# A change to a kernel

A Trainium2 kernel in raw Bass. Each change is traced through the code before it is run; then its result is given, and at the end why.

## The inputs

From the reference program:

~~~python
D_MODEL = 1024
BATCH = 1
SEQ = 512
DEPTH = 2
N_MIXERS = 4
D_FF = 2816
NORM_EPS = 1e-6
N_SUBLAYERS = 3
N_ADA = 3 * N_SUBLAYERS
POOL_WINDOWS = (2, 4, 8, 16)
POOL_GROUP = D_MODEL // len(POOL_WINDOWS)
POOL_MAX_W = max(POOL_WINDOWS)
FOX_HEADS = 16
FOX_HEAD_DIM = D_MODEL // FOX_HEADS
FOX_BLOCK = 128
S5_GROUP = 16
S5_GROUPS = D_MODEL // S5_GROUP
S5_STATE = 64
S5_DT_MIN = 1e-3
S5_DT_MAX = 1e-1
CONV_WIDTH = 3
LAYERS_PER_MIXER = tuple(len(range(m, DEPTH, N_MIXERS)) for m in range(N_MIXERS))
HEAD_DIM = 64
A_HEADS = 8
B_HEADS = 4
DILATED_CONFIGS = ((128, 1), (512, 4), (2048, 16))
MAX_WINDOW = 2048
Q_BLOCK = 128
A_WIDTH = A_HEADS * HEAD_DIM
B_QK_WIDTH = B_HEADS * 2 * HEAD_DIM
B_V_WIDTH = B_HEADS * 2 * HEAD_DIM
ATTN_IN = 3 * A_WIDTH + 2 * B_QK_WIDTH + B_V_WIDTH
ATTN_OUT = A_WIDTH + B_V_WIDTH
ATTN_SPLITS = (A_WIDTH, 2 * A_WIDTH, 3 * A_WIDTH, 3 * A_WIDTH + B_QK_WIDTH, 3 * A_WIDTH + 2 * B_QK_WIDTH)
LRU_WIDTH = D_MODEL
LRU_BLOCKS = 8
def setup_inputs(seed=0):
    out = dict(first_inputs(seed))
    for name, value in second_inputs(seed + 1).items():
        if name != "x":
            out[name + "_2"] = value
    return out
def setup_inputs(seed=0):
    import zlib
    import numpy as np
    out = dict(_drawn_inputs(seed))
    spreads = {}
    factors = {'norm_g': 3.893,
     'pool_scale': 3.228,
     'fox_q_gain': 8.0,
     'fox_k_gain': 8.0,
     'attn_norm_2': 3.626,
     'a_q_norm_2': 32.708,
     'a_k_norm_2': 40.372,
     'b_q_norm_2': 7.292,
     'b_k_norm_2': 7.352,
     'b_sub_norm_2': 157.857,
     'b_lam_q1_2': 32.448,
     'b_lam_k1_2': 200.0,
     'rec_norm_2': 20.439,
     'rec_conv_b_2': 13.783,
     'rec_gate_a_b_2': 58.646,
     'rec_gate_x_b_2': 57.278,
     'ffn_norm_2': 18.45,
     'ffn_conv_b_2': 31.924}
    for name, (base, spread) in spreads.items():
        noise = np.random.default_rng([zlib.crc32(name.encode()), seed]).standard_normal(out[name].shape)
        drawn = base * np.exp(spread * noise) if base else spread * noise
        out[name] = __import__('jax').numpy.asarray(drawn.astype(out[name].dtype))
    for name, factor in factors.items():
        out[name] = (out[name] * factor).astype(out[name].dtype)
    return out
~~~

## The kernel

This version passes the check below. Parts that the changes do not touch are left out, as marked.

~~~python
from contextlib import ExitStack, nullcontext
import numpy as np
import concourse.bass as bass
from concourse import mybir
F32, F32R, BF16, I32 = mybir.dt.float32, mybir.dt.float32r, mybir.dt.bfloat16, mybir.dt.int32
ALU = mybir.AluOpType
ACT = mybir.ActivationFunctionType
S, D, KT = 512, 1024, 8
DFF, FFN2 = 2816, 3072
NSUB = 6
ADA = 3 * D
EPS = 1e-6
# ... lines 13 to 19 left out
BLOCKS = [(kt, qt) for kt in range(4) for qt in range(kt, 4)]
# ... lines 21 to 29 left out
SUM_SLOT = 3
# ... lines 31 to 38 left out
_COLS = [("adab", NSUB * 24), ("ng", NSUB * KT), ("cond", KT), ("pscale", KT), ("attn_norm", KT), ("rec_norm", KT),
# ... lines 40 to 56 left out
def cols(h):
    return slice(0, S) if h is None else slice(HALF * h, HALF * h + HALF)
# ... lines 59 to 124 left out
    for st, after in zip(plan, plan[1:] + [None]):
# ... lines 126 to 129 left out
def build(nc, A, out, upto=None):
    plan, NCH = make_plan(upto)
    ctx = ExitStack()
    with ctx:
# ... lines 134 to 152 left out
        with ExitStack() as temps:
            WK = sb("WK", [128, 4, S], F32, temps)
            SG = sb("SG", [128, 2, S], F32, temps)
            PR = sb("PR", [128, 2, S], F32, temps)
# ... lines 157 to 159 left out
        TBa = sb("TBa", [128, 2, 1280])
        TBb = sb("TBb", [128, 1280])
        par = sb("par", [128, NCOL])
        ident = sb("ident", [128, 128])
# ... lines 164 to 170 left out
        st4 = sb("st4", [128, 6, 4])
# ... lines 172 to 175 left out
        Z = sb("Z", [128, 4, 4])
        rz = sb("rz", [128, 4, 4])
# ... lines 178 to 180 left out
        QB = arena[:, 0:4096].rearrange("p (k t) -> p k t", k=KT)
        KB = arena[:, 4096:8192].rearrange("p (k t) -> p k t", k=KT)
        VB = arena[:, 8192:12288].rearrange("p (k c) -> p k c", k=4)
        XIN = QB.rearrange("p k t -> p (k t)").rearrange("p (a c) -> p a c", a=4)
# ... lines 185 to 188 left out
        ada_tiles = [acc[:, 1, 1024:2048], acc[:, 1, 2048:3072], piece[:, 0:1024]]
        accf = acc[:, :, :].rearrange("p a c -> p (a c)")
        SP_ = accf[:, 0:5120].rearrange("p (s c) -> p s c", s=4)
        OT = accf[:, 5120:6144].rearrange("p (s q w) -> p s q w", s=2, q=4)
        OT_flat = lambda pair: OT[:, pair % 2, :, :].rearrange("p q w -> p (q w)")
        TB = [TBb[:, :], piece[:, 0:1280], TBa[:, 0, :], TBa[:, 1, :]]
        SQ_JUNK = piece[:, 1280:1536].bitcast(BF16).rearrange("p (q w) -> p q w", q=4)
        ZT = arena[:, 0:4096].rearrange("p (a c) -> p a c", a=4)
        acc_tiles = acc[:, :, :].rearrange("p a c -> p (a c)").rearrange("p (k t) -> p k t", k=12)
        spare_tiles = piece[:, :].rearrange("p (k t) -> p k t", k=3)
        def lru_r(t):
            o = (4096 if t < 4 else 10240) + 512 * (t % 4)
            return arena[:, o:o + 512]
        def lru_i(t):
            return acc_tiles[:, t, :]
        def lru_t(t):
            if t >= 6:
                return bands[:, 512 * (t % 2):512 * (t % 2) + 512]
            return (SG, PR, HT)[t // 2][:, t % 2, :]
        def lru_a(t):
            return arena[:, 512 * (t - 2):512 * (t - 2) + 512] if 2 <= t < 6 else spare_tiles[:, t % 2, :]
        XOUT = acc_tiles[:, 0:8, :].rearrange("p k t -> p (k t)").rearrange("p (a c) -> p a c", a=4)
        lru_x = spare_tiles[:, 2, :]
        def gelu_at(i):
            return acc_tiles[:, 8:12, :] if i == 0 else WK[:, :, :]
        PS = [ctx.enter_context(nc.psum_tensor(f"PS{i}", [128, 4, 512], F32)) for i in range(2)]
        def plain(fox, i):
            return fox or i >= COMBINED
        def tile_of(fox, i):
            return i if fox else SECOND[i]
        def before(pair, a, b):
            n = min(max(pair - PAIRS, 0), COMBINED)
            return a * (pair - n) + b * n
        def t_rounds(fox, i):
# ... lines 223 to 228 stand in the diff
        raw_full = [sem(f"raw_full{r}") for r in range(RING)]
        ada0_in = [sem(f"ada0_in{i}") for i in range(8)]
        ada_in = [sem(f"ada_in{i}") for i in range(ADA_RING)]
        bias_in = [sem(f"bias_in{i}") for i in range(4)]
        hi_done, lo_done, chunk_used, bank_free = (sem(n) for n in (
            "hi_done", "lo_done", "chunk_used", "bank_free"))
        ident_in, cond_in, mods_in, rest_in, bands_in = (sem(n) for n in (
            "ident_in", "cond_in", "mods_in", "rest_in", "bands_in"))
        x_in = [sem(f"x_in{i}") for i in range(2)]
        ones_done, identb_done, bonesr_done, first_squares, x_copied, root_kept = (sem(n) for n in (
            "ones_done", "identb_done", "bonesr_done", "first_squares", "x_copied", "root_kept"))
        x_copied_vec, x_copied_late = (sem(n) for n in ("x_copied_vec", "x_copied_late"))
        cond_act, cond_wide, cond_done, ada0_step, ada_step = (sem(n) for n in (
            "cond_act", "cond_wide", "cond_done", "ada0_step", "ada_step"))
        xt_done, x_ready, sq_ready, sq_added, sq_used, mean_ready = (sem(n) for n in (
            "xt_done", "x_ready", "sq_ready", "sq_added", "sq_used", "mean_ready"))
        tile_done = sem("tile_done")
        seed_ready, root_ready, rb_ready = (sem(n) for n in (
            "seed_ready", "root_ready", "rb_ready"))
        ht_done, hh_done, h_ready, vec_step, act_step = (sem(n) for n in (
            "ht_done", "hh_done", "h_ready", "vec_step", "act_step"))
        gate_act, act_hi, a_ready, conv_base, tap_done, prod = (sem(n) for n in (
            "gate_act", "act_hi", "a_ready", "conv_base", "tap_done", "prod"))
        qk_square, qk_stat, qk_var, qk_root, qk_done, v_half = (sem(n) for n in (
            "qk_square", "qk_stat", "qk_var", "qk_root", "qk_done", "v_half"))
        qk_hi, qk_lo, f_read, f_wide = (sem(n) for n in ("qk_hi", "qk_lo", "f_read", "f_wide"))
        f_neg, f_exp, f_log, cum_done, cum_out = (sem(n) for n in (
            "f_neg", "f_exp", "f_log", "cum_done", "cum_out"))
        score_done, s_ready, p_ready, tr_done, pt_act, pt_vec = (sem(n) for n in (
            "score_done", "s_ready", "p_ready", "tr_done", "pt_act", "pt_vec"))
        pv_done, pv_read, sub_normed, o_turned, o_hi, o_ready = (sem(n) for n in (
            "pv_done", "pv_read", "sub_normed", "o_turned", "o_hi", "o_ready"))
        bias_masked, rz_ready, combined, sub_summed, rz_spread, rz_copied = (sem(n) for n in (
            "bias_masked", "rz_ready", "combined", "sub_summed", "rz_spread", "rz_copied"))
# ... lines 263 to 281 left out
        def root_bank(ps, h):
            return ps[:, 2 + h, 0:HALF] if h is not None else ps[:, 2:4, 0:HALF]
        def P(name, i=0, n=1):
            c = COL[name] + i
            return par[:, c:c + n]
        def attn_scales(fox):
            return [0, 0, 1, 1] if fox else [2, 3, 4, 5]
        def qk_dst(fox, i):
            if fox:
                return (QB if i < 2 else KB)[:, 4 * (i % 2):4 * (i % 2) + 4, :]
            return (QB if i % 2 == 0 else KB)[:, 4 * (i // 2):4 * (i // 2) + 4, :]
        block = ctx.enter_context(nc.Block())
        @block.sync
        def _(sp):
            x_rows = A["x"].rearrange("b (a p) c -> p (b a) c", p=128)
            nmod = COL["cond"]
            sp.dma_start(P("cond", 0, KT), A["params"][:, nmod:nmod + KT]).then_inc(cond_in, 16)
            sp.dma_start(ident[:, :], A["ident"]).then_inc(ident_in, 16)
# ... lines 300 to 302 left out
            def load(c, slot):
                sp.dma_start(raw[:, slot, :], A["stream"][c, :, :]).then_inc(raw_full[slot], 16)
# ... lines 305 to 344 left out
        def _(pl):
# ... lines 346 to 356 left out
            for st in plan:
                if st["kind"] == "attend":
                    if st["fox"]:
                        pl.wait_ge(rest_in, 48)
                        pl.wait_ge(cum_done, 1)
                        for qt in range(4):
                            pl.dma_start(negcum[:, SEG[qt]:SEG[qt + 1]], HT[0:HEADS, 0, 0:128 * (qt + 1)]).then_inc(cum_out, 16)
                        pl.wait_ge(cum_out, 64)
                    for i in range(PAIRS):
# ... lines 366 to 370 left out
                        for u in range(2):
                            h, slot = 2 * tile_of(st["fox"], i) + u, 2 * (pair % 2) + u
                            if st["fox"]:
                                pl.dma_start(TB[slot], negcum[h:h + 1, :].broadcast_to((128, SEG[4]))).then_inc(bias_in[slot], 16)
                            else:
                                table = h if h < 8 else 8 + (h - 8) // 2
                                pl.dma_start(TB[slot], A["alibi"][table, :, :]).then_inc(bias_in[slot], 16)
                        for u in range(2) if st["fox"] else ():
                            slot = 2 * (pair % 2) + u
                            pl.wait_ge(bias_in[slot], 16 * (i // 2 + 1))
                            for qt in range(4):
                                diagonal = TB[slot][:, SEG[qt + 1] - 128:SEG[qt + 1]]
# ... lines 383 to 409 left out
        def _(act):
# ... lines 411 to 426 left out
            F(P("cond", 0, KT), P("cond", 0, KT), ACT.Silu).then_inc(cond_act, 1)
            act.wait_ge(ones_done, 1)
            F(st4[:, 5, :], ones[:, 0:4], ACT.Abs_reciprocal_sqrt)
            act.wait_ge(ident_in, 16)
            F(identb[:, :], ident[:, :], ACT.Copy).then_inc(identb_done, 1)
# ... lines 432 to 441 left out
            def first_square(a, i):
                F(WK[:, a, :] if i == 0 else (WK[:, 2, :], SH0)[a], XIN[:, a, 512 * i:512 * i + 512], ACT.Square,
                  accum_out=st4[:, 3 + i, a:a + 1]).then_inc(first_squares, 1)
            def square(nm, k, h=None):
# ... lines 446 to 452 left out
                slot = (i - 1) % 3 if i >= 1 and k else SUM_SLOT
                F(WK[:, slot, cols(h)], X[:, k, cols(h)], ACT.Square).then_inc(sq_ready, 1)
            def seed(nm, h):
                act.wait_ge(mean_ready, norm_at(nm, h))
                a = slice(2 * h, 2 * h + 2) if nm["n"] else slice(0, 4)
                F(st4[:, 1, a], st4[:, 0, a], ACT.Abs_reciprocal_sqrt).then_inc(seed_ready, 1)
# ... lines 459 to 498 left out
            def pair_exp(pair, i, rounds):
                n = 0
                for rnd, qts in enumerate(ROUNDS):
                    for u in range(2):
                        for qt in qts:
# ... lines 504 to 506 left out
                            slot = 2 * (pair % 2) + u
                            act.wait_ge(s_ready, 8 * pair + n)
                            if n == 1 and pair >= 2:
                                act.wait_ge(rz_ready, pair - 1)
                            seg = SP_[:, slot, SEG[qt]:SEG[qt + 1]]
                            F(seg, seg, ACT.Exp, bias=NM[:, slot, qt:qt + 1], scale=-1.0,
                              accum_out=Z[:, slot, qt:qt + 1]).then_inc(p_ready, 1)
            def turned_copies(pair, i, fox, g):
# ... lines 515 to 517 left out
                for r, (bank, mine) in enumerate(t_rounds(fox, i)):
                    n = min(4, 10 * (1 + plain(fox, i)) - m)
                    if mine:
                        act.wait_ge(tr_done, before(pair, 5, 3) + r + 1)
                        F(PTS[:, m:m + n, :], attend_bank(bank, g)[:, 0:128 * n], ACT.Copy).then_inc(pt_act, 1)
                    m += n
            def hidden_group(st, e, g, c_end, cv, j, dt, it):
# ... lines 525 to 543 left out
                F(dst, PR[:, :, :], ACT.Copy).then_inc(act_hi, 1)
            for st in plan:
# ... lines 546 to 625 left out
                elif kind == "attproj":
# ... lines 627 to 629 left out
                    for i in range(4):
# ... lines 631 to 651 left out
                        for p in range(2):
# ... lines 653 to 656 left out
                            F(PR[:, :, :], SG[:, :, :], ACT.Abs_reciprocal_sqrt).then_inc(qk_root, 1)
# ... lines 658 to 673 left out
                elif kind == "attend":
                    p0, fox = st["a"] // 2, st["fox"]
                    for i in range(2, PAIRS + 2):
                        if i < PAIRS:
                            pair_exp(p0 + i, i, (0,))
                        if plain(fox, i - 2):
# ... lines 680 to 682 left out
                            F(OT_flat(p0 + i - 2), attend_bank(7, g), ACT.Copy).then_inc(rz_copied, 1)
                        if i < PAIRS:
                            pair_exp(p0 + i, i, (1,))
                        if 4 <= i < 4 + COMBINED and not fox:
                            act.wait_ge(o_turned, i - 4 + 1)
                            F(HH[:, SECOND[i - 4], :], attend_bank(TURN_BANK, g), ACT.Copy, scale=gains[:, 6:7]).then_inc(o_hi, 1)
# ... lines 689 to 694 left out
                        if plain(fox, i - 2):
                            F(HH[:, tile_of(fox, i - 2), :], OT_flat(b), ACT.Copy).then_inc(o_hi, 1)
                        else:
# ... lines 698 to 701 left out
                            for qt in range(4):
                                F(SQ_JUNK[:, qt, :], OT[:, b % 2, qt, :], ACT.Square, accum_out=SZ[:, b % 2, qt:qt + 1])\
                                    .then_inc(sub_summed, 1)
                elif kind == "rec":
# ... lines 706 to 727 left out
                    def sigmoids(t0, half):
                        for t in (t0, t0 + 1):
                            ps, b = PS[(g0 + half) % 2], 2 * (t % 2)
                            F(lru_r(t), ps[:, b, :], ACT.Sigmoid, bias=P("gbias", 2 * t)).then_inc(gates_done, 1)
                            F(lru_i(t), ps[:, b + 1, :], ACT.Sigmoid, bias=P("gbias", 2 * t + 1)).then_inc(gates_done, 1)
# ... lines 733 to 812 left out
        def _(dve):
# ... lines 814 to 837 left out
            def log1p_half(w, e, z, p):
                link(TS(z, e, 2.0, None, ALU.add))
                link(nc.vector.reciprocal(z, z))
# ... lines 841 to 848 left out
            def late_constants():
                dve.wait_ge(rest_in, 48)
                link(TS(sp4[:, 0, :], P("aparam", 0, KT), -1.0, None, ALU.mult))
                link(TS(sp4[:, 6, :], sp4[:, 0, :], 0.0, None, ALU.max))
                TT(sp4[:, 0, :], sp4[:, 0, :], P("aparam", 0, KT), ALU.min).then_inc(sp_neg, 1)
                link(nc.vector.tensor_tensor_reduce(WK[:, 0, 0:64], P("lam", 0, 64), P("lam", 64, 64), 1.0, 0.0,
                                                    ALU.mult, ALU.add, lam[:, 0:1]))
                nc.vector.tensor_tensor_reduce(WK[:, 0, 64:128], P("lam", 128, 64), P("lam", 192, 64), 1.0, 0.0,
                                               ALU.mult, ALU.add, lam[:, 1:2]).then_inc(lam_dot, 1)
                for i, (nm, f) in enumerate([("fq", 0.125), ("fk", 1.0), ("aq", 0.125), ("ak", 1.0), ("bq", 0.125),
                                             ("bk", 1.0), ("bsub", 1.0 - 0.2)]):
                    TS(gains[:, i:i + 1], P(nm), f, None, ALU.mult)
# ... lines 861 to 883 left out
            def ada0_done(k):
                dve.wait_ge(ada0_step, 2 * k + 2)
                shift, scale = mod[:, 0, k:k + 1], mod[:, 0, 8 + k:9 + k]
                TT(shift, shift, P("adab", k), ALU.add)
                link(STT(scale, scale, scale0[:, k:k + 1], P("ng", k), ALU.add, ALU.mult))
            def first_square(a, i):
                junk = (SG if i == 0 else PR)[:, a % 2, :]
                src = XIN[:, a, 512 * i:512 * i + 512]
                nc.vector.tensor_tensor_reduce(junk, src, src, 1.0, 0.0, ALU.mult, ALU.add,
                                               st4[:, 3 + i, a:a + 1]).then_inc(first_squares, 1)
            def first_mean(nm):
                dve.wait_ge(first_squares, 8)
                link(TT(st4[:, 0, :], st4[:, 3, :], st4[:, 4, :], ALU.add))
                TS(st4[:, 0, :], st4[:, 0, :], 1.0 / D, EPS, ALU.mult, ALU.add).then_inc(mean_ready, 1)
# ... lines 898 to 924 left out
            def norm_mean(nm, h):
                dve.wait_ge(sq_used, norm_at(nm, h) - 1)
                a, ps = slice(2 * h, 2 * h + 2), PS[nm["g"] % 2]
                TS(st4[:, 0, a], ps[:, 2 + h, STAT + a.start:STAT + a.stop], 1.0 / D, EPS, ALU.mult, ALU.add)\
                    .then_inc(mean_ready, 1)
            def norm_root(nm, h):
                a = slice(2 * h, 2 * h + 2) if nm["n"] else slice(0, 4)
                v, y, t_ = st4[:, 0, a], st4[:, 1, a], st4[:, 2, a]
# ... lines 933 to 936 left out
            def h_scale(nm, j):
                (k, h), s = h_parts(nm)[j], nm["s"]
                gain = mod[:, s, 8 + k:9 + k] if s is not None else P(nm["gain"], nm["gcol"] + k)
# ... lines 940 to 1004 left out
            def modulation(s):
                lo = 16 if s == 0 else 0
                link(TT(mod[:, s, lo:24], mod[:, s, lo:24], P("adab", 24 * s + lo, 24 - lo), ALU.add))
                if s:
                    link(STT(mod[:, s, 8:16], mod[:, s, 8:16], 1.0, P("ng", KT * s, KT), ALU.add, ALU.mult))
# ... lines 1010 to 1012 left out
                if s == 1:
                    link(TT(gate, gate, P("pscale", 0, KT), ALU.mult))
# ... lines 1015 to 1024 left out
                    if by_chunk:
                        dve.wait_ge(chunk_used, c + n)
                    else:
                        dve.wait_ge(tile_done, st["td"] + n)
                    x, p = X[:, k, cols(h)], PS[g % 2][:, k - 4, cols(h)]
                    if gate is None:
                        ins = TT(x, p, x, ALU.add)
                    else:
                        ins = STT(x, p, gate[:, k:k + 1], x, ALU.mult, ALU.add)
                    ins.then_inc(bank_free if k == 7 and h != 0 else x_ready, 1)
                for t in range(st["full"]):
                    split_until(c + chunks_to(nt, t) + RING - 1)
                    add_x(4 + t)
                    for k in (1, 2, 3, 4) if t == 0 else (4 + t,):
                        add_square(nm, k)
                norm_head(nm, add_x)
            def pair_scores(pair, i, fox, g, rounds):
                if 0 in rounds and i >= 2:
                    dve.wait_ge(tr_done, before(pair - 1, 5, 3))
                for rnd, qts in enumerate(ROUNDS):
                    for u in range(2) if rnd in rounds else ():
                        slot = 2 * (pair % 2) + u
                        if rnd == 0 and fox:
                            dve.wait_ge(bias_masked, 2 * pair + u + 1)
                        elif rnd == 0:
                            dve.wait_ge(bias_in[slot], 16 * (4 + i // 2 + 1))
                        dve.wait_ge(score_done, 6 * pair + 2 * rnd + u + 1)
                        for qt in qts:
                            w, o = 128 * (qt + 1), (128 if qt == 2 else 0)
                            nc.vector.tensor_tensor_reduce(
                                SP_[:, slot, SEG[qt]:SEG[qt + 1]], attend_bank(u + 2 * (rnd == 1), g)[:, o:o + w],
                                TB[slot][:, SEG[qt]:SEG[qt + 1]], -1.0, 3e38,
                                ALU.add, ALU.min, NM[:, slot, qt:qt + 1]).then_inc(s_ready, 1)
            def pair_sums(pair, i, fox):
# ... lines 1059 to 1065 stand in the diff
                TT(rz[:, slot + 1, :], rz[:, slot + 1, :], Z[:, slot, :], ALU.mult).then_inc(rz_ready, 1)
                dve.wait_ge(rz_ready, pair + 1)
                for qt in (3, 2, 1, 0):
                    first, second = (SP_[:, slot + u, SEG[qt]:SEG[qt + 1]] for u in range(2))
                    STT(first, second, rz[:, slot + 1, qt:qt + 1], first, ALU.mult, ALU.add).then_inc(combined, 1)
            def turned_copies(pair, i, fox, g):
                if pair >= 1:
                    dve.wait_ge(pv_done, pair)
                m = 0
                for r, (bank, on_act) in enumerate(t_rounds(fox, i)):
                    n = min(4, 10 * (1 + plain(fox, i)) - m)
                    if not on_act:
                        dve.wait_ge(tr_done, before(pair, 5, 3) + r + 1)
                        nc.vector.tensor_copy(PTS[:, m:m + n, :], attend_bank(bank, g)[:, 0:128 * n]).then_inc(pt_vec, 1)
                    m += n
            def hidden_group(st, e, g, cv, j, dt, it):
                dve.wait_ge(a_ready, e + 1 + it * 2)
                if st["conv"] is None:
                    dve.wait_ge(gate_act, e + 1 + it * 2)
                    TT(PR[:, :, :], SG[:, :, :], PS[g % 2][:, 2:4, :], ALU.mult).then_inc(bank_free, 1)
                else:
                    for tap in (1, 0):
                        sh = 2 - tap
                        for t in range(4):
                            col = COL["ffnconv"] + ((st["conv"] * 12 + j) * 4 + t) * 4 + tap
                            w = par[:, col:col + 1] if isinstance(it, int) else par[:, bass.ds(it * 32 + col, 1)]
                            dve.wait_ge(conv_base if tap else tap_done, 4 * cv + t + 1 + it * 8)
                            y = WK[:, t, sh:S]
                            ins = STT(y, PS[g % 2][:, t, 0:S - sh], w, y, ALU.mult, ALU.add)
                            if tap:
                                ins.then_inc(tap_done, 1)
                            elif t == 3:
                                ins.then_inc(bank_free, 1)
                    dve.wait_ge(gate_act, e + 1 + it * 2)
                    TT(PR[:, :, :], SG[:, :, :], WK[:, 2:4, :], ALU.mult).then_inc(prod, 1)
# ... lines 1101 to 1103 left out
                TT(dst, PR[:, :, :], hi.bitcast(F32), ALU.subtract).then_inc(a_ready, 1)
            for st in plan:
                kind, c, g = st["kind"], st["c"], st["g"]
                if kind == "start":
# ... lines 1108 to 1118 left out
                    link(TS(scale0[:, :], P("adab", KT, KT), 1.0, None, ALU.add))
# ... lines 1120 to 1236 left out
                elif kind == "attproj":
                    for i in range(4):
                        c += 4
                        if st["fox"] and i == 0:
# ... lines 1241 to 1247 left out
                            m, p, mn = accf[0:HEADS, 5120:5632], SG[0:HEADS, 0, :], PR[0:HEADS, 0, :]
                            link(TS(mn, PS[(g + 1) % 2][0:HEADS, 0, :], P("bf")[0:HEADS, :], None, ALU.add))
# ... lines 1250 to 1258 left out
                            nc.vector.tensor_tensor_scan(HT[0:HEADS, 0, :], ones[0:HEADS, 0:1].broadcast_to((HEADS, S)), p,
# ... lines 1260 to 1267 left out
                        for p in range(2):
# ... lines 1269 to 1272 left out
                            y, t = PR[:, :, :], WK[:, 2 * p:2 * p + 2, :]
# ... lines 1274 to 1298 left out
                elif kind == "attend":
                    p0, fox = st["a"] // 2, st["fox"]
                    for i in range(2, PAIRS + 2):
# ... lines 1302 to 1311 left out
                        if plain(fox, i - 2):
                            o = OT_flat(b)
                            dve.wait_ge(rz_copied, before(b + 1, 1, 0))
                            TT(o, attend_bank(6, g), o, ALU.mult).then_inc(pv_read, 1)
                        else:
                            if i >= 4:
                                dve.wait_ge(o_turned, i - 3)
                            TT(OT[:, b % 2, :, :], attend_bank(6, g).rearrange("p (q w) -> p q w", q=4),
                               rz[:, 2 * (b % 2), :].unsqueeze(2).broadcast_to((128, 4, 128)), ALU.mult)\
# ... lines 1321 to 1323 left out
                        if 3 <= i and not plain(fox, i - 3):
# ... lines 1325 to 1327 left out
                            TT(ot, ot, RS[:, b % 2, :].unsqueeze(2).broadcast_to((128, 4, 128)), ALU.mult)\
                                .then_inc(sub_normed, 1)
                        if 4 <= i < 4 + COMBINED and not fox:
                            k = SECOND[i - 4]
                            dve.wait_ge(o_hi, p0 + FINISHED[fox][i - 4])
                            STT(HL[:, k, :], attend_bank(TURN_BANK, g), gains[:, 6:7], HH[:, k, :].bitcast(F32),
# ... lines 1334 to 1336 left out
                        if plain(fox, i - 2):
                            k = tile_of(fox, i - 2)
# ... lines 1339 to 1449 left out
        def _(pe):
            MM = nc.tensor.matmul
            def unit(c, half, g, operands, first, last, dc=0, swap=False, lo_after=None, signal=None, after_halves=False):
# ... lines 1453 to 1457 left out
                if lo_after:
                    for j in range(4):
                        MM(PS[g % 2][:, j, :], weights(wh, j), operands(j)[0], start=first, stop=False)
                        MM(PS[g % 2][:, j, :], weights(wl, j), operands(j)[0], start=False, stop=False)
                    pe.wait_ge(*lo_after)
                    for j in range(4):
                        mm = MM(PS[g % 2][:, j, :], weights(wh, j), operands(j)[1], start=False, stop=last)
                else:
                    for j in range(4):
                        xh, xl = operands(j)
                        if swap:
                            w = slice(512 * half, 512 * half + 512)
# ... lines 1470 to 1472 left out
                        for i, (l, x) in enumerate(trio):
                            mm = MM(PS[g % 2][:, j, :], l, x, start=(first and i == 0), stop=(last and i == 2),
                                    skip_group_check=after_halves)
# ... lines 1476 to 1497 left out
            def halved_units(c, g, nm, inserts, skip_after):
                ps, m = PS[g % 2], nm["m"]
                for h in range(2):
                    for k in range(m):
# ... lines 1502 to 1510 left out
                        if first:
                            pe.wait_ge(x_ready, nm["x"])
                            for j in range(4):
                                if j == 3:
                                    pe.wait_ge(bank_free, g - 1)
                                MM(ps[:, j, cols(h)], weights(wh, j), hh, start=True, stop=False, skip_group_check=True)
                                MM(ps[:, j, cols(h)], weights(wl, j), hh, start=False, stop=False, skip_group_check=True)
                        pe.wait_ge(h_ready, at_)
                        for j in range(4):
                            o = ps[:, j, cols(h)]
                            mm = MM(o, weights(wh, j), hl, start=False, stop=False, skip_group_check=True)
                            if not first:
                                MM(o, weights(wh, j), hh, start=False, stop=False, skip_group_check=True)
                                mm = MM(o, weights(wl, j), hh, start=False, stop=False, skip_group_check=True)
# ... lines 1525 to 1532 left out
            def keep_busy(g, n):
                for _ in range(n):
                    MM(PS[g % 2][:, 1, :], identb[:, :], identb[:, :].unsqueeze(1).broadcast_to((128, 4, 128)),
                       start=True, stop=True, skip_group_check=True)
            def square_sums(nm, h):
                ps = PS[nm["g"] % 2]
                pe.wait_ge(sq_added, nm["sa"] + x_parts(nm).index((7, h)))
                for a in (2 * h, 2 * h + 1):
                    mm = MM(ps[:, 2 + h, STAT + a:STAT + a + 1], WK[:, SUM_SLOT, 128 * a:128 * a + 128], ones[:, 0:1],
                            start=True, stop=True, skip_group_check=True)
                mm.then_inc(sq_used, 1)
            def first_pair(c, g, nm):
                def part(u, r, k, w, x, start, stop):
                    for j in range(4):
                        o = 512 * (k % 2) + 128 * j
                        mm = MM(PS[(g + u) % 2][:, j, :], w[:, r, o:o + 128], x[:, k, :], start=start, stop=stop)
                    return mm
                def high(u, k):
                    cc = c + 2 * (k // 2) + u
                    pe.wait_ge(hi_done, cc + 1)
                    part(u, cc % RING, k, wh, HH, k == 0, False)
                    pe.wait_ge(lo_done, cc + 1)
                    part(u, cc % RING, k, wl, HH, False, False)
                def low(u, k):
                    cc = c + 2 * (k // 2) + u
                    pe.wait_ge(h_ready, nm["h"] + k + 1)
                    mm = part(u, cc % RING, k, wh, HL, False, k == KT - 1)
                    if k % 2:
                        mm.then_inc(chunk_used, 1)
                for k in range(KT):
                    pe.wait_ge(hh_done, nm["h"] + k + 1)
                    high(0, k)
                    if k == KT - 1:
                        low(0, k)
                    if k == 0:
                        pe.wait_ge(x_copied_late, 4)
                    high(1, k)
                    if k < KT - 1:
                        low(0, k)
                    low(1, k)
            def spread_root(nm, h):
                ps, halves = PS[nm["g"] % 2], (h,) if nm["n"] else (0, 1)
# ... lines 1575 to 1582 stand in the diff
                    pe.wait_ge(out_rows, 1)
                else:
                    pe.wait_ge(bank_free, g - 1)
                for a in range(4):
                    for k in range(4):
                        mm = nc.tensor.transpose(PS[g % 2][:, a, 128 * k:128 * k + 128],
                                                 X[:, 4 * half + k, 128 * a:128 * a + 128], ident[:, :])
                mm.then_inc(xt_done, 1)
            def last_rows(st, c, g, nt):
                pe.wait_ge(bank_free, g - 1)
                for k in range(nt):
                    r, w = (c + k // 2) % RING, slice(512 * (k % 2), 512 * (k % 2) + 512)
                    if k % 2 == 0:
                        pe.wait_ge(lo_done, c + k // 2 + 1)
                    for a in range(4):
                        t = slice(128 * a, 128 * a + 128)
                        for i, (l, x) in enumerate(((AH[:, k, t], wh[:, r, w]), (AH[:, k, t], wl[:, r, w]),
                                                    (AL[:, k, t], wh[:, r, w]))):
                            mm = MM(PS[g % 2][:, a, :], l, x, start=(k == 0 and i == 0), stop=(k == nt - 1 and i == 2))
                        if k == nt - 1:
                            mm.then_inc(tile_done, 1)
                    if k % 2 and k < nt - 1:
                        mm.then_inc(chunk_used, 1)
                    if k == 4:
                        turn_back(g + 1, 0)
                    if k == 8:
                        turn_back(g + 1, 1)
            def tilewise(st, c, g, nt, operand, ready=None):
                nm, behind = st["next"], 0
                order, signals, _ = tail_signals(nt, st["full"])
                pe.wait_ge(bank_free, g - 1)
                for t, h in order:
                    if h == 1:
                        pe.wait_ge(x_ready, x_count(nm, x_parts(nm).index((4 + t, 0))))
                    for k in range(nt):
# ... lines 1618 to 1620 left out
                            pe.wait_ge(lo_done, c + b // 8 + 1)
                        if h == 1 and behind == 6:
                            pe.wait_ge(bank_free, nm["g"] - 1)
                            square_sums(nm, 0)
                        if h == 1 and behind == 11:
                            spread_root(nm, 0)
                        behind += h == 1
                        if ready and k == 0:
                            pe.wait_ge(*ready(t))
                        xh, xl = (x[:, cols(h)] for x in operand(t, k))
                        w = slice(128 * (b % 8), 128 * (b % 8) + 128)
                        for i, (l, x) in enumerate(((wh[:, r, w], xh), (wh[:, r, w], xl), (wl[:, r, w], xh))):
                            mm = MM(PS[g % 2][:, t, cols(h)], l, x, start=(k == 0 and i == 0),
                                    stop=(k == nt - 1 and i == 2), skip_group_check=True)
                        if b % 8 == 7 and h != 0:
                            mm.then_inc(chunk_used, 1)
                    if nm and not signals[t, h][0]:
                        mm.then_inc(tile_done, 1)
            def score_mms(pair, k, g, rounds):
                for rnd, qts in enumerate(ROUNDS):
                    for qt in qts if rnd in rounds else ():
                        w, o = 128 * (qt + 1), (128 if qt == 2 else 0)
                        for u in range(2):
                            rows = slice(64 * u, 64 * u + 64)
                            mm = MM(attend_bank(u + 2 * (rnd == 1), g)[:, o:o + w], QB[rows, k, 128 * qt:128 * qt + 128],
                                    KB[rows, k, 0:w], start=True, stop=True, skip_group_check=True)
                            if qt == qts[-1]:
                                mm.then_inc(score_done, 1)
            def value_mms(pair, i, fox, g):
                bank, slot, col = attend_bank(6, g), 2 * (pair % 2), 128 * tile_of(fox, i)
                pe.wait_ge(pt_act, before(pair + 1, 2, 2))
                if plain(fox, i):
                    pe.wait_ge(rz_ready, pair + 1)
# ... lines 1654 to 1663 stand in the diff
                    for kt in range(4):
                        for u in range(2):
                            at_, n = 10 * u + KT_AT[kt], 4 - kt
                            mm = MM(bank[64 * u:64 * u + 64, 128 * kt:512], VB[:, kt, col + 64 * u:col + 64 * u + 64],
                               PTS[:, at_:at_ + n, :].rearrange("p n q -> p (n q)"), start=(kt == 0), stop=(kt == 3),
                               skip_group_check=True)
                else:
                    for qt in range(4):
                        for kt in range(qt + 1):
                            mm = MM(bank[:, 128 * qt:128 * qt + 128], PTS[:, KT_AT[kt] + qt - kt, :], VB[:, kt, col:col + 128],
                                    start=(kt == 0), stop=(kt == qt), skip_group_check=True)
                mm.then_inc(pv_done, 1)
            def transposes(pair, i, fox, g):
                if plain(fox, i):
                    pe.wait_ge(p_ready, 8 * pair + 8)
                    blocks = [(u, kt, qt) for u in range(2) for kt, qt in BLOCKS]
                else:
                    pe.wait_ge(combined, 4 * (i + 1))
                    blocks = [(0, kt, qt) for kt, qt in BLOCKS]
                for r, (bank, _) in enumerate(t_rounds(fox, i)):
                    if bank == 6 and r < 3 and pair >= 1:
                        pe.wait_ge(pv_read, pair)
                    if r == 4 and fox:
                        pe.wait_ge(pt_act, before(pair, 2, 2) + 1)
                    if r == 3 and not fox:
                        pe.wait_ge(pt_act, before(pair, 2, 2) + 1)
                    if r == 4 and not fox:
                        pe.wait_ge(pt_vec, before(pair, 3, 1) + 1)
                    for m, (u, kt, qt) in enumerate(blocks[4 * r:4 * r + 4]):
                        mm = nc.tensor.transpose(attend_bank(bank, g)[:, 128 * m:128 * m + 128],
                                                 SP_[:, 2 * (pair % 2) + u, SEG[qt] + 128 * kt:SEG[qt] + 128 * kt + 128],
                                                 ident[:, :])
                    mm.then_inc(tr_done, 1)
            def turn_pair(pair, i, fox, g):
                pe.wait_ge(sub_normed, i + 1)
                if i:
                    pe.wait_ge(o_ready, KT - 1 + FINISHED[fox][i - 1])
                for qt in range(4):
                    mm = nc.tensor.transpose(attend_bank(TURN_BANK, g)[:, 128 * qt:128 * qt + 128],
                                             OT[:, pair % 2, qt, :], ident[:, :])
                mm.then_inc(o_turned, 1)
            def h_tile(k, j):
                return HH[:, k, :], HL[:, k, :]
            def a_tile(k, j):
                return AH[:, k, :], AL[:, k, :]
            for st in plan:
                kind, c, g, n = st["kind"], st["c"], st["g"], st["n"]
                h_ready_at = lambda k: [(h_ready, st["h"] - KT + k + 1)]
                nm = plan[plan.index(st) - 1] if kind in ("ffn", "attproj", "rec", "poolmix") else None
                if kind == "start":
                    pe.wait_ge(ident_in, 16)
# ... lines 1715 to 1722 stand in the diff
                            pe.wait_ge(x_in[k // 4], 16)
                        if k == 6:
                            pe.wait_ge(cond_done, 1)
                        for a in range(4):
                            mm = nc.tensor.transpose(PS[k // 4][:, k % 4, 128 * a:128 * a + 128],
                                                     XIN[:, a, 128 * k:128 * k + 128], ident[:, :])
                        mm.then_inc(xt_done, 1)
                elif kind == "norm":
                    if st["m"] == 0:
                        pe.wait_ge(x_copied, 3)
                        pe.wait_ge(x_copied_vec, 1)
                        spread_root(st, 0)
                        pe.wait_ge(identb_done, 1)
                        keep_busy(0, 5)
                elif kind == "ffn":
                    e = st["e"]
                    c_last = c + sum(4 * ng + nt for ng, nt in st["halves"])
                    for ng, nt in st["halves"]:
                        pairs, e2 = ng // 2, e
                        if nm:
                            if st is plan[2]:
                                first_pair(c, g, nm)
                            else:
                                group(c, g, KT, h_tile, h_ready_at, nm=nm)
                                group(c + 4, g + 1, KT, h_tile)
                            c, g, e2, pairs, nm = c + 8, g + 2, e2 + 2, pairs - 1, None
                        with pe.Fori(0, pairs) as it:
                            for u in range(2):
                                group(c + 4 * u, g + u, KT, h_tile, dc=it * 8, dg=it * 2)
                        c, g, e2 = c + 8 * pairs, g + 2 * pairs, e2 + 2 * pairs
                        if ng % 2:
                            group(c, g, KT, h_tile)
                            c, g, e2 = c + 4, g + 1, e2 + 1
                        for half in range(2):
# ... lines 1757 to 1764 left out
                elif kind == "poolmix":
                    for h in range(2):
                        for part in range(2):
# ... lines 1768 to 1772 left out
                            r, ps = (c + part) % RING, PS[(g + part) % 2]
                            for kk in range(4):
                                k, w = 4 * part + kk, slice(256 * kk, 256 * kk + 256)
                                pe.wait_ge(h_ready, nm["h"] + KT * h + k + 1)
                                for a in (2 * h, 2 * h + 1):
                                    o, t = ps[:, a, 256 * (kk // 2):256 * (kk // 2) + 256], slice(128 * a, 128 * a + 128)
                                    for i, (l, x) in enumerate(((HH[:, k, t], wh[:, r, w]), (HH[:, k, t], wl[:, r, w]),
                                                                (HL[:, k, t], wh[:, r, w]))):
                                        mm = MM(o, l, x, start=(kk == 0 and i == 0), stop=(kk == 3 and i == 2),
                                                skip_group_check=True)
# ... lines 1783 to 1790 left out
                    def pool(d, h=None):
                        half, j, o = d // 4, d % 4, d // 2 * 2 * BAND
                        for b in {None: (0, 1, 2, 3), 0: (0, 1), 1: (1, 2, 3)}[h]:
# ... lines 1794 to 1796 left out
                            mm = MM(PS[(g + 2 + half) % 2][:, j, 128 * b + lo:128 * b + hi], ZT[:, b, 128 * d:128 * d + 128],
                                    bands[:, w + lo:w + hi], start=(b == (1 if h else 0)),
                                    stop=(b == (1 if h == 0 else 3)), skip_group_check=True)
# ... lines 1800 to 1813 left out
                elif kind == "attproj":
                    q = st["q"]
                    def stat(gq, ts, idx):
                        def go():
                            pe.wait_ge(bonesr_done, 1)
                            for t in ts:
                                pe.wait_ge(qk_lo, idx + t + 1)
                                MM(PS[gq % 2][:, t, :], bonesr[:, :], SH[:, t, :], start=True, stop=False)
                                MM(PS[gq % 2][:, t, :], bonesr[:, :], SL[:, t, :], start=False, stop=True).then_inc(qk_stat, 1)
                        return go
                    def forget(c=c, g=g):
# ... lines 1825 to 1828 left out
                        for k in range(KT):
                            MM(bank[0:48, :], wh[:, r, 128 * k:128 * k + 48], HH[:, k, :], start=(k == 0), stop=False,
                               skip_group_check=True)
                            mm = MM(bank[0:HEADS, :], wh[:, r, 128 * k:128 * k + HEADS], HL[:, k, :], start=False,
                                    stop=(k == KT - 1), skip_group_check=True)
                        mm.then_inc(chunk_used, 1)
                    inserts = None
                    for i in range(6):
# ... lines 1837 to 1844 left out
                        else:
                            if i == 5:
                                def scores(pair, i, rounds, s_read, g=g, fox=st["fox"], q=st["q"]):
                                    def go():
# ... lines 1849 to 1853 left out
                                        score_mms(pair, tile_of(fox, i), g + 1, rounds)
# ... lines 1855 to 1866 left out
                elif kind == "attend":
                    p0, fox = st["a"] // 2, st["fox"]
                    for i in range(2, PAIRS + 2):
# ... lines 1870 to 1872 left out
                        if i < PAIRS:
                            pe.wait_ge(s_ready, 8 * (p0 + i))
                            score_mms(p0 + i, tile_of(fox, i), g, (0, 1))
# ... lines 1876 to 1878 left out
                        if i < PAIRS:
                            pe.wait_ge(s_ready, 8 * (p0 + i) + 4)
                            score_mms(p0 + i, tile_of(fox, i), g, (2,))
# ... lines 1882 to 1916 left out
def _pack(inp):
# ... lines 1918 to 1988 left out
    put("cond", cols(f["c"]))
# ... lines 1990 to 2011 left out
    put("lam", np.broadcast_to(lam, (128, 256)))
    at, to = np.arange(128)[:, None], np.arange(BAND)[None]
# ... lines 2014 to 2020 left out
def _tables():
    ident = np.eye(128, dtype=np.float32)
# ... lines 2023 to 2029 left out
    for h in range(12):
        c = count if h < 8 else causal * 1
        b = np.where(c > 0, np.log(np.maximum(c, 1)) - slopes[h].astype(np.float64) * dist, MASKED)
        for qt in range(4):
            alibi[h, :, SEG[qt]:SEG[qt + 1]] = b[128 * qt:128 * qt + 128, 0:128 * (qt + 1)]
    return ident, mask, bones, alibi
def kernel(**inputs):
# ... lines 2037 to 2039 left out
    ident, mask, bones, alibi = _tables()
    arrays = {"x": np.ascontiguousarray(inputs["x"]), "ada_w": np.ascontiguousarray(inputs["ada_w"]),
              "stream": stream, "params": params, "ident": ident, "mask": mask, "bones": bones, "alibi": alibi}
# ... lines 2043 to 2049 left out
~~~

## The check

Each version is built for the chip and then run in the instruction-level simulator with its race detector on. The run must end, and the outputs must be finite and agree with the reference within bounds. A version can fail by a data race, a semaphore race, a deadlock, NaN or inf, wrong values, a read of memory that it has not written, or a refusal by the build. The simulator fills memory that was never written with NaN and refuses most reads of bytes that still belong to an earlier tile. The race detector takes semaphore waits and drains, with what follows from them, as order. Queue order serves between TensorE's matmuls and transposes, except in the row-tile case below; on another engine it does not order a compute instruction's write after an earlier compute instruction's read, whatever the distance. It also counts as data races, when nothing orders them, two engines on one PSUM bank and 32-partition quadrant, reads included; two matmuls from different row tiles of one tiling mode into one bank and quadrant; and two Pool instructions in which different Q7 cores both read or both write the same 16 partitions, the cores being counted from each operand's start partition. A wait on an engine's compute instruction covers its earlier compute instructions. Most reads of SBUF or PSUM bytes last written under another tensor's name are refused, padding included.

## Change 1, to the kernel above

~~~diff
--- before.py
+++ after.py
@@ -223,6 +223,8 @@
             if i == 0:
                 return T_AHEAD[fox]
             return T_FIRST if fox else T_PLAIN if plain(fox, i) else T_COMBINED
+        def rz_wide(fox, i):
+            return QB[:, tile_of(fox, i), :]
         def attend_bank(b, g):
             return PS[(g + b // 4) % 2][:, b % 4, :]
         negcum = nc.dram_tensor("negcum", (HEADS, SEG[4]), F32, kind="Internal").ap()
@@ -1059,7 +1061,9 @@
                 slot = 2 * (pair % 2)
                 dve.wait_ge(p_ready, 8 * pair + 8)
                 if plain(fox, i):
-                    nc.vector.reciprocal(rz[:, slot:slot + 2, :], Z[:, slot:slot + 2, :]).then_inc(rz_ready, 1)
+                    nc.vector.reciprocal(rz_wide(fox, i).rearrange("p (q u f) -> p u q f", q=4, u=2),
+                                         Z[:, slot:slot + 2, :].unsqueeze(3).broadcast_to((128, 2, 4, 64)))\
+                        .then_inc(rz_ready, 1)
                     return
                 link(nc.vector.reciprocal(rz[:, slot:slot + 2, :], Z[:, slot:slot + 2, :]))
                 link(TS(rz[:, slot + 1, :], rz[:, slot + 1, :], lam[:, 5:6], None, ALU.mult))
@@ -1575,8 +1579,8 @@
                 pe.wait_ge(root_ready, norm_at(nm, h))
                 for a in (a for half in halves for a in (2 * half, 2 * half + 1)):
                     o = 128 * (a % 2)
-                    mm = MM(ps[:, 2 + a // 2, o:o + 128], st4[:, 1, a:a + 1].broadcast_to((128, 128)), ident[:, :],
-                            start=True, stop=True, skip_group_check=True)
+                    mm = nc.tensor.transpose(ps[:, 2 + a // 2, o:o + 128], st4[:, 1, a:a + 1].broadcast_to((128, 128)),
+                                             ident[:, :])
                 mm.then_inc(rb_ready, 1)
             def turn_back(g, half):
                 if half:
@@ -1654,10 +1658,8 @@
                     if not fox:
                         pe.wait_ge(pt_vec, before(pair, 3, 1) + 2)
                     for qt in range(4):
-                        for u in range(2):
-                            mm = MM(attend_bank(7, g)[64 * u:64 * u + 64, 128 * qt:128 * qt + 128],
-                                    rz[:, slot + u, qt:qt + 1].broadcast_to((128, 64)), ident[:, :],
-                                    start=True, stop=True, skip_group_check=True)
+                        t = slice(128 * qt, 128 * qt + 128)
+                        mm = nc.tensor.transpose(attend_bank(7, g)[:, t], rz_wide(fox, i)[:, t], ident[:, :])
                     mm.then_inc(rz_spread, 1)
                 pe.wait_ge(pt_vec, before(pair + 1, 3, 1))
                 if plain(fox, i):
@@ -1715,8 +1717,8 @@
                     pe.wait_ge(cond_act, 1)
                     for i in range(KT):
                         o = 128 * (i % 4)
-                        mm = MM(PS[1][:, 2 + i // 4, o:o + 128], P("cond", i).broadcast_to((128, 128)), ident[:, :],
-                                start=True, stop=True, skip_group_check=True)
+                        mm = nc.tensor.transpose(PS[1][:, 2 + i // 4, o:o + 128], P("cond", i).broadcast_to((128, 128)),
+                                                 ident[:, :])
                     mm.then_inc(cond_wide, 1)
                     for k in range(KT):
                         if k % 4 == 0:
~~~

### Trace

1. Hunks in order.
   - Hunk 1 adds `rz_wide(fox, i)`, the 512-column tile `QB[:, tile_of(fox, i), :]` in `arena[:, 0:4096]`.
   - Hunk 2 (`pair_sums`, plain branch) makes the VectorE reciprocal write that tile, from `Z` broadcast 64 wide, instead of `rz`. `rz_ready` is still raised by 1.
   - Hunk 3 (`spread_root`) turns the identity matmul into a TensorE transpose into bank 2 or 3 of `PS[nm["g"] % 2]`.
   - Hunk 4 (`value_mms`, plain branch) replaces eight half-height matmuls into bank 7 with four full-height transposes of `rz_wide`. `rz_spread` is raised once as before.
   - Hunk 5 (start) turns the eight `cond` matmuls into transposes into `PS[1]`, banks 2 and 3.

2. Layout of hunk 2. The view `"p (q u f) -> p u q f"` with q=4, u=2, f=64 gives column 128q + 64u + f, so 4·2·64 = 512 fills the tile. The source `Z[:, slot:slot + 2, :]` is [128,2,4]. `unsqueeze(3)` and the broadcast make it [128,2,4,64], the same index order. Element (u=1, q=2, f=5) lands at 256+64+5 = 325 and holds 1/Z[p, slot+1, 2]. The output has steps 64, 128 and 1 behind the partition dim, so three free dims. Dim 0 alone carries the partitions, as the Trainium skill's SBUF page requires. Each element is named once on the output, and the step-0 input is only a read. The shape is legal.

3. Layout of hunk 4. For qt=2 the slice is 256:384. Input column 64u+f of that slice at partition q holds 1/Z[q, slot+u, 2]. The transpose puts it at output partition 64u+f, column 256+q. The old matmul wrote `attend_bank(7, g)[64u:64u+64, 128qt:...]` with lhsT `rz[:, slot+u, qt]` broadcast to 64 against `ident`, giving out[m, q] = rz[q]. The values and places match, so the copy to `OT_flat` and the product with bank 6 see the same matrix.

4. Does the reciprocal overwrite Q before the scores have read it? `score_mms(pair, tile_of(fox, i), ...)` reads `QB[rows, k, ...]` for both row halves. Each u raises `score_done` on its last qt of each of three rounds, six per pair. VectorE waits for `6 * pair + 2 * rnd + u + 1` before each round of biased sums, up to 6·pair+6. Those sums raise `s_ready`. ScalarE waits for `s_ready` at `8 * pair + n` before each Exp, and the Exps raise `p_ready`. `pair_sums` waits for `p_ready` at `8 * pair + 8`. For pair 0 that means p_ready 8, after s_ready 8, after score_done 6. For a middle pair 3 it is 32, 32 and 24, and for pair 7 it is 64, 64 and 48. Both row tiles signal separately. The write-after-read is ordered.

5. Does another pair still need that tile? In fox, pair i uses tile i only. In the second attention, `qk_dst` puts i=0 into QB tiles 0:4 and i=2 into 4:8, and `SECOND[i]` selects one tile for scores, V columns and output alike. `HH[:, SECOND[i - 4], :]` and `HH[:, tile_of(...), :]` fill the output tiles, so a repeated entry would already overwrite an output tile. The list itself is left out; the one-tile-per-pair use in printed lines makes it a permutation. A later pair's scores therefore read another tile.

6. Does a late Q write land on the new values? The Q projections precede the scores that read them, and the reciprocal follows those scores through step 4. The bytes stay under the name `arena`, so no other tensor's padding or name enters. The placement of `PTS` is left out; no printed line puts it in `arena[:, 0:4096]`, and PTS blocks written for an early pair there would already hit Q of later pairs.

7. Who waits for `rz_wide`? `value_mms` has `pe.wait_ge(rz_ready, pair + 1)` ahead of the transposes, and `rz_ready` rises once per pair in both branches. For pair 7 the wait is 8. The reciprocal carries the increment itself, so completion is what is waited on. ScalarE's `act.wait_ge(rz_ready, pair - 1)` still guards the reuse of `Z`, since the one reader of `Z` in the plain branch carries the signal.

8. Readers of plain `rz`. The old ones were the removed matmuls. The printed `rz[:, 2 * (b % 2), :]` is inside the `else` of `plain`, and the combined branch still writes both `rz` slots. No printed reader is left without a writer. `slot` in `value_mms` becomes unused, which is harmless.

9. Reuse of arena after attention. The last reader of QB is now pair 7's transpose. It raises `rz_spread`, whose bank the `rz_copied` copy reads. VectorE waits for `rz_copied`, forms the product with `pv_read`, and the output tiles go on to the projection. A later `lru_a` or Q write lies behind that projection's results. The same chain orders it.

10. Bank 7 conflicts. The transposes sit where the matmuls stood, behind `pt_act` and, for non-fox, `pt_vec ... + 2`. The footprint over all four quadrants and 512 columns equals that of the eight old matmuls. `rz_spread` stays on the last instruction, and TensorE matmuls complete in program order. No new overlap arises, and the change from column tiles to full width removes tile concurrency.

11. Accumulation state. The transposes lose `skip_group_check=True`; is a group open in those banks? In `spread_root` the target is the other PSUM tensor than the one `tilewise` accumulates in: at `behind == 6` TensorE waits for `bank_free` at `nm["g"] - 1` before touching it. The statistics there are single start/stop matmuls. Bank 7 holds closed transposes and spreads, and transposes into bank 6 already follow the partially stopped value group. At the start, banks 2 and 3 of `PS[1]` precede any printed group. Nothing partial is lost: every such output is written whole, and none is accumulated onto.

12. Numbers and legality of hunks 3 and 5. `st4`, `par` and `ident` come from `sb(...)` with no dtype, as `X`-style fp32 operands; `ident` already serves fp32 transposes from `X` and from `XIN`, a view of the same arena as `rz_wide`. The output is F32 PSUM. The Trainium skill's PSUM page says transposes write the input dtype uncast, so fp32 in and out agree, and its two-byte word pairing does not apply. With in = column c broadcast to 128, out[m, q] = c[q], as before. The skill does not state a restriction on a step-0 data operand; the TensorE page defines the transpose as `in.T @ identity`, placing the same broadcast in the position the old matmul used. Some risk remains in that operand form.

13. Neighbouring signals: `rb_ready`, `cond_wide` and `rz_spread` each remain on the last instruction, with unchanged totals. Waits `root_ready`, `cond_act` and `ident_in` remain ahead. No space is allocated.

14. Weighing. No fault was found. The riskiest new access is the VectorE write over the pair's Q tile, closed by `dve.wait_ge(p_ready, 8 * pair + 8)` with the chain back to `score_done`. The remaining doubt is the builder's view of broadcast transposes and the unseen buffer placements. The forecast is that the version passes.

Verdict before the run: it passes the check (chance of passing: 83 in 100).

### Result

The version passed the check. It also gave the right result on a Trainium2 chip.

## Why change 1 passed

A near version failed with a data race:

~~~text
RaceCondition: Single-core race (core 0)
WRITE(PR) without proper synchronization with prior op WRITE(TBa) that updates bias_in2 to 16, but this WRITE only waited on bias_in2 >= 0. The prior op is SDMA packets on SWDGE queue 0 (qPoolDynamic) engines 0,1,2,3,4,5,6,7,8,9,10,11,12,13,14,15 (#134 on engine 0).
Prior Instruction I-432 :  PL DMACopy wait:S[qk_done]>=8 out=[dt.float32@TBa_set:[[2560, 128], [1, 1280]]] in=[dt.float32@negcum_set+2560:[[0, 128], [1, 1280]]] queue=qPoolDynamic mode=Copy oob_is_err=True cce_op=AluOpType.bypass single_packet=False ant_dge_precooked=False  update:S[bias_in2]+=16
[cut]
~~~

From that version to this one:

~~~diff
--- before.py
+++ after.py
@@ -224,6 +224,6 @@
                 return T_AHEAD[fox]
             return T_FIRST if fox else T_PLAIN if plain(fox, i) else T_COMBINED
-        def rz_wide(pair):
-            return PR[:, pair % 2, :]
+        def rz_wide(fox, i):
+            return QB[:, tile_of(fox, i), :]
         def attend_bank(b, g):
             return PS[(g + b // 4) % 2][:, b % 4, :]
@@ -1062,5 +1062,5 @@
                 dve.wait_ge(p_ready, 8 * pair + 8)
                 if plain(fox, i):
-                    nc.vector.reciprocal(rz_wide(pair).rearrange("p (q u f) -> p u q f", q=4, u=2),
+                    nc.vector.reciprocal(rz_wide(fox, i).rearrange("p (q u f) -> p u q f", q=4, u=2),
                                          Z[:, slot:slot + 2, :].unsqueeze(3).broadcast_to((128, 2, 4, 64)))\
                         .then_inc(rz_ready, 1)
@@ -1660,5 +1660,5 @@
                     for qt in range(4):
                         t = slice(128 * qt, 128 * qt + 128)
-                        mm = nc.tensor.transpose(attend_bank(7, g)[:, t], rz_wide(pair)[:, t], ident[:, :])
+                        mm = nc.tensor.transpose(attend_bank(7, g)[:, t], rz_wide(fox, i)[:, t], ident[:, :])
                     mm.then_inc(rz_spread, 1)
                 pe.wait_ge(pt_vec, before(pair + 1, 3, 1))
~~~

The reciprocal now writes 512 columns of live storage, so it could break by overwriting Q that a score matmul still reads. The chain in the code closes this. `score_mms` raises `score_done` six times a pair. `pair_scores` waits for `6 * pair + 2 * rnd + u + 1` and raises `s_ready`. `pair_exp` waits for `8 * pair + n` and raises `p_ready`. `dve.wait_ge(p_ready, 8 * pair + 8)` stands ahead of the write. Each pair has its own Q tile, and `pe.wait_ge(rz_ready, pair + 1)` orders the transposes behind it.

The near version wrote `PR[:, pair % 2, :]`. `PR` is allocated inside `temps`, `TBa` after it, and the message reports a write under `PR` against one under `TBa`, so the two share bytes. I-432 fills `TBa` from `negcum_set+2560`, which is 2·1280: head 2, so pair 1, u 0, slot 2. The unordered write is likely pair 0's reciprocal; the cut message does not name it. It waited only for `bias_in2 >= 0`. Returning `QB[:, tile_of(fox, i), :]` keeps the write off the bias tables. The deciding rule comes from the message: a write over bytes a DMA fills must be ordered, either ahead of that DMA's issue or after its completion, the latter as by a wait on its semaphore or what follows from such a wait. The Trainium skill's DMA page agrees that only the full 16 means the data has landed.

The trace in hindsight. The forecast was right. Step 4 decided it; its counts recompute: score_done 6, 24, 48 and s_ready and p_ready 8, 32, 64 for pairs 0, 3 and 7. The pass settles the doubt of step 12 about a step-0 broadcast as the transpose's data operand, and the result on the chip agrees. Step 5 inferred that `SECOND` is a permutation, step 6 that `PTS` lies off `arena[:, 0:4096]`, step 11 which PSUM tensor `nm["g"]` selects, and step 12 the default dtype of `sb`; all four rested on left-out lines.

To carry over. When an intermediate is moved into borrowed SBUF, check both that the old contents' last reader is waited for and that no other tensor allocated over the same bytes, such as a DMA-filled table, is live there.
